# A change to a kernel

A Trainium2 kernel in raw Bass. Each change is traced through the code before it is run; then its result is given, and at the end why.

## The inputs

From the reference program:

~~~python
D_MODEL = 1024
BATCH = 1
SEQ = 256
DEPTH = 1
CHUNK = 64
CONV_CH = D_MODEL
CONV_K = 31
D_INNER = 2 * D_MODEL
HEAD_DIM = 64
N_HEADS = D_INNER // HEAD_DIM
N_GROUPS = 8
HEADS_PER_GROUP = N_HEADS // N_GROUPS
D_STATE = 128
SSM_CONV_K = 4
XBC_CH = D_INNER + 2 * N_GROUPS * D_STATE
FFN_HIDDEN = ((8 * D_MODEL // 3 + 255) // 256) * 256
RMS_EPS = 1e-6
LN_EPS = 1e-5
OFF_Z = 2 * CONV_CH
OFF_XBC = OFF_Z + D_INNER
OFF_DT = OFF_XBC + XBC_CH
OFF_GATE = OFF_DT + N_HEADS
IN_COLS = OFF_GATE + 2 * D_MODEL
LRU_HEADS = 16
LRU_HEAD_DIM = 64
D_LRU = LRU_HEADS * LRU_HEAD_DIM
SC_GROUPS = 8
SC_GROUP_DIM = 64
D_SC = SC_GROUPS * SC_GROUP_DIM
D_MIX = D_LRU + D_SC
D_IN = 2 * D_LRU + 3 * D_SC
LRU_CONV_WIDTH = 4
SC_CONV_WIDTH = 3
RG_C = 8.0
D_FF = 3 * D_MODEL
FFN_CONV_WIDTH = 3
EPS = 1e-6
_drawn_inputs = setup_inputs
def setup_inputs(seed=0):
    out = dict(first_inputs(seed))
    for name, value in second_inputs(seed + 1).items():
        if name != "x":
            out[name + "_2"] = value
    return out
def setup_inputs(seed=0):
    import zlib
    import numpy as np
    out = dict(_drawn_inputs(seed))
    spreads = {}
    factors = {'gate_b': 8.0,
     'glu_b': 4.783,
     'conv_ln_b': 5.726,
     'conv_pw_b': 3.452,
     'ssm_conv_b': 2.689,
     'norm1_g_2': 5.926,
     'lru_conv_b_2': 27.568,
     'lru_ba_2': 64.0,
     'lru_bx_2': 64.0,
     'norm2_g_2': 46.376,
     'final_g_2': 7.493}
    for name, (base, spread) in spreads.items():
        noise = np.random.default_rng([zlib.crc32(name.encode()), seed]).standard_normal(out[name].shape)
        drawn = base * np.exp(spread * noise) if base else spread * noise
        out[name] = jnp.asarray(drawn.astype(out[name].dtype))
    for name, factor in factors.items():
        out[name] = (out[name] * factor).astype(out[name].dtype)
    return out
~~~

## The kernel

This version passes the check below. Parts that the changes do not touch are left out, as marked.

~~~python
from contextlib import ExitStack
import numpy as np
import concourse.bass as bass
from concourse import mybir
F32 = mybir.dt.float32
F32R = mybir.dt.float32r
ALU = mybir.AluOpType
ACT = mybir.ActivationFunctionType
P = 128
T = 256
D = 1024
KD = D // P
TT = T // P
PIECE = 8 * P
RING = 8
LEAD = 6
PAIRS = RING // 2
CONV_K = 31
PAD = CONV_K - 1
GROUPS = 8
# ... lines 21 to 35 left out
RMS_EPS = 1e-6
LN_EPS = 1e-5
# ... lines 38 to 42 left out
GATES0 = LOOP0 + 8 * (GROUPS - 2)
TAIL0 = GATES0 + 2 * KD + 2
IN_AT, OUT_AT = (0, 1, 3, 4, 6, 7), (2, 5)
PW0 = TAIL0 + 2
MIX0 = PW0 + KD
UP1 = MIX0 + KD
# ... lines 49 to 80 left out
    def up(self, instruction):
        instruction.then_inc(self.sem, 1)
        self.n += 1
        return self.value()
# ... lines 85 to 89 left out
def hybrid_kernel(nc, x_in, weights, params_in, w_dt, lru_w, consts, out):
    cs_dram = nc.dram_tensor("cs_dram", [HEADS + HPG, T], F32).ap()
    stack = ExitStack()
    with stack:
        def sb(name, shape, dt=F32, scope=stack):
            return scope.enter_context(nc.sbuf_tensor(name, shape, dt))
        def sem(name):
            return stack.enter_context(nc.semaphore(name))
# ... lines 98 to 107 left out
        mean = sb("mean", [P, T])
        moment = sb("moment", [P, TT])
# ... lines 110 to 113 left out
        ones = cst[:, P:2 * P]
# ... lines 115 to 117 left out
        acc = sb("acc", [P, KD, T], scope=s1)
# ... lines 119 to 124 left out
        sq_wide = sb("sq_wide", [P, KD, PAD + T])
        m_wide = sb("m_wide", [P, KD, T])
# ... lines 127 to 139 left out
        part = sb("part", [P, 2, T], scope=s3)
# ... lines 141 to 161 left out
        lru_lo = sb("lru_lo", [P, KD, T], F32R, s6)
        s6.close()
        xp, rg = sq_wide, m_wide
        A = [stack.enter_context(nc.psum_tensor(f"A{i}", [P, 512], F32)) for i in range(4)]
        B = stack.enter_context(nc.psum_tensor("B", [P, 4, 512], F32))
        sums = A[3][:, 0:TT]
        rstd = A[3][:, T:2 * T]
        def acc_out(m):
            return B[:, m // 2, (m % 2) * T:(m % 2 + 1) * T]
        loaded = [sem(f"loaded{i}") for i in range(PAIRS)]
        x_loaded, const_loaded = sem("x_loaded"), sem("const_loaded")
        hi_ready, lo_ready, pieces_done = sem("hi_ready"), sem("lo_ready"), sem("pieces_done")
        pad_ready = sem("pad_ready")
        squares_ready, sums_ready = sem("squares_ready"), sem("sums_ready")
        mean_ready, scale_ready, rstd_ready = sem("mean_ready"), sem("scale_ready"), sem("rstd_ready")
        staged, stage_hi, operand_ready = sem("staged"), sem("stage_hi"), sem("operand_ready")
        act_steps, dve_steps = sem("act_steps"), sem("dve_steps")
# ... lines 179 to 189 left out
        conv_sum_ready, centred, conv_norm, mix_drained = (
            sem("conv_sum_ready"), sem("centred"), sem("conv_norm"), sem("mix_drained"))
        x_new, lru_w_loaded, c_ready, sp_exp = sem("x_new"), sem("lru_w_loaded"), sem("c_ready"), sem("sp_exp")
# ... lines 193 to 197 left out
        def col(name, c, n=1):
            return par[:, AT[name] + c:AT[name] + c + n]
# ... lines 200 to 203 left out
        def _(sp_):
# ... lines 205 to 211 left out
            with sp_.Fori(1, rounds) as r:
                for q in range(PAIRS):
                    sp_.wait_ge(lo_ready, r * RING + (2 * q + 2 - RING))
# ... lines 215 to 217 left out
            for q in range(rounds * PAIRS, PIECES // 2):
                s = q % PAIRS
                sp_.wait_ge(lo_ready, 2 * (q - PAIRS) + 2)
                sp_.dma_start(raw[:, 2 * s:2 * s + 2, :], weights[q]).then_inc(loaded[s], 16)
            for c in range(KD):
                sp_.wait_ge(out_ready, c + 1)
                sp_.dma_start(out[:, c, :], m_wide[:, c, :]).then_inc(stored, 16)
            sp_.wait_ge(stored, 16 * KD)
        @block.gpsimd
        def _(pool):
# ... lines 228 to 232 left out
            def rsqrt(n):
                pool.wait_ge(mean_ready, n)
                nc.gpsimd.tensor_tensor(scale[:, :], moment[:, :], half[:, :], ALU.pow).then_inc(scale_ready, 1)
            def split_lo(p, turn=0):
                s = p % RING
                pool.wait_ge(hi_ready, p + 1 + 8 * turn)
                nc.gpsimd.tensor_tensor(w_lo[:, s, :], raw[:, s, :], w_hi[:, s, :].bitcast(F32),
                                        ALU.subtract).then_inc(lo_ready, 1)
            rsqrt(1)
            pool.wait_ge(lo_ready, LEAD)
            for p in range(GLU0 + LEAD, TURN0 + LEAD):
                split_lo(p)
            for p in range(TURN0, LOOP0):
                split_lo(p + LEAD)
                if p == TURN0 + 4:
                    rsqrt(2)
            with pool.Fori(0, GROUPS - 2) as i:
                for n in range(8):
# ... lines 251 to 258 stand in the diff
            mm = nc.tensor.matmul
            def tile(slot, j, hi, lo, dst, first, last, free=False):
                wh = w_hi[:, slot, j * P:(j + 1) * P]
                wl = w_lo[:, slot, j * P:(j + 1) * P]
                mm(dst, wh, lo, start=first, stop=False, skip_group_check=free)
                mm(dst, wh, hi, start=False, stop=False, skip_group_check=free)
                return mm(dst, wl, hi, start=False, stop=last, skip_group_check=free)
            def chunk_piece(p, turn, dst, hi, lo, operand=0):
                pe.wait_ge(lo_ready, p + 1 + 8 * turn)
                for k in range(KD):
                    if operand:
                        pe.wait_ge(operand_ready, operand + k + 1)
                    ins = tile(p % RING, k, hi[:, k, :], lo[:, k, :], dst, k == 0, k == KD - 1)
                ins.then_inc(pieces_done, 1)
            def clear_accumulators():
# ... lines 274 to 280 stand in the diff
                            pe.wait_ge(squares_ready, n0 + c + 1)
                        ins = mm(sums[:, t:t + 1], src[:, c, t * P:(t + 1) * P], ones[:, 0:1], start=c == 0,
                                 stop=c == KD - 1)
                ins.then_inc(sums_ready, 1)
            def spread_scale(n):
                pe.wait_ge(scale_ready, n)
                for t in range(TT):
                    ins = mm(rstd[:, t * P:(t + 1) * P], scale[:, t:t + 1].to_broadcast([P, P]), ident, start=True,
                             stop=True)
                ins.then_inc(rstd_ready, 1)
            pe.wait_ge(const_loaded, 48)
            square_sums(acc, 0)
            spread_scale(1)
            for k in range(KD):
                pe.wait_ge(operand_ready, k + 1)
                ins = mm(A[2][0:HEADS, 0:T], wdt[:, k, :], acc[:, k, :], start=k == 0, stop=k == KD - 1)
            ins.then_inc(dt_raw_ready, 1)
            pe.wait_ge(pad_ready, 4)
            clear_accumulators()
            for c in range(KD):
                for j in range(2):
# ... lines 302 to 305 left out
                    chunk_piece(GLU0 + 2 * c + j, 0, A[2 * (c % 2) + j][:, 0:T], h_hi, h_lo)
# ... lines 307 to 309 left out
            for n, src in enumerate([dtw[0:HEADS, 0, 0:P], dtw[0:HEADS, 0, P:T], dtw[0:HEADS, 1, 0:P],
                                     dtw[0:HEADS, 1, P:T], dtw[0:HEADS, 2, 0:P]]):
                ins = nc.tensor.transpose(A[3][:, n * HEADS:(n + 1) * HEADS], src, ident[0:HEADS, 0:HEADS])
# ... lines 313 to 321 left out
            def cb(g):
# ... lines 323 to 325 left out
                mm(A[3][:, T:T + P], gb[:, 0, P:T], gb[:, 1, P:T], start=True, stop=True).then_inc(cb_ready, 1)
# ... lines 327 to 342 left out
            def y_sums(g):
# ... lines 344 to 348 left out
                ins.then_inc(sums_ready, 1)
            def y_scale(g):
                spread_scale(g + 2)
            def out_piece(p, turn, g, c):
                pe.wait_ge(lo_ready, p + 1 + 8 * turn)
# ... lines 354 to 358 left out
            def group_turn(g, base, t):
                for s in range(6):
                    single(base + IN_AT[s], 6 + s, t, g)
                    if s in (1, 3):
                        out_piece(base + OUT_AT[s // 2], t, g - 1, s // 2)
                    if s in chain:
                        chain[s](g)
# ... lines 366 to 369 left out
            with pe.Fori(0, GROUPS - 2) as i:
                group_turn(i + 1, LOOP0, i)
            g = GROUPS - 1
            for s in range(2 * KD):
                single(GATES0 + s + (s >= 2) + (s >= 4), 6 * GROUPS + s)
                if s in (1, 3):
                    out_piece(GATES0 + OUT_AT[s // 2], 0, g - 1, s // 2)
                if s in chain:
                    chain[s](g)
                if s == 8:
                    pe.wait_ge(scale_read, GROUPS + 1)
                    pe.wait_ge(conv_sum_ready, 1)
                    for c in range(KD):
                        ins = mm(A[3][:, 0:T], ones, acc[:, c, :], start=c == 0, stop=c == KD - 1)
# ... lines 384 to 390 stand in the diff
            for m in range(KD):
                if m < 3:
                    pe.wait_ge(drained, 6 * GROUPS + 2 * KD - 2 + m)
                else:
                    pe.wait_ge(mix_drained, m - 2)
                chunk_piece(PW0 + m, 0, ring_bank(64 + m), conv_hi, conv_lo, KD if m == 0 else 0)
            for m in range(KD):
                if m < 3:
                    pe.wait_ge(mix_drained, KD - 2 + m)
                else:
                    pe.wait_ge(squares_ready, 2 * KD + m - 2)
                chunk_piece(MIX0 + m, 0, ring_bank(72 + m), h_hi, h_lo, 2 * KD if m == 0 else 0)
            square_sums(sq_wide, 2 * KD)
            spread_scale(11)
            square_sums(sq_wide, 3 * KD)
            spread_scale(12)
            def up_pair(base, j, turn, read=None, n=None, first_operand=0):
                for half_ in range(2):
                    if n is not None:
                        pe.wait_ge(read, n)
                    chunk_piece(base + 2 * j + half_, turn, A[j % 2 * 2 + half_][:, 0:T], h_hi, h_lo,
                                first_operand if half_ == 0 else 0)
            up_pair(UP1, 0, 0, first_operand=3 * KD)
            up_pair(UP1, 1, 0)
            for j in range(2, 4):
                up_pair(UP1, j, 0, staged, STAGED_FFN1 + j - 1)
            with pe.Fori(1, UP1_TURNS) as i:
                for j in range(4):
                    up_pair(UP1, j, i, staged, i * 4 + (STAGED_FFN1 + j - 1))
            for j in range(UP1_TURNS * 4, KF):
                up_pair(UP1, j, 0, staged, STAGED_FFN1 + j - 1)
            def down_turns(p, turns, operand):
                with pe.Fori(0, turns) as i:
                    for m in range(KD):
                        pe.wait_ge(lo_ready, p + m + 1 + 8 * i)
# ... lines 426 to 435 left out
            for n in range(DOWN1_REST * KD):
                p = DOWN1 + 2 * KD + n // 8
                m, k = n // DOWN1_REST, n % DOWN1_REST
                if n % 8 == 0:
                    pe.wait_ge(lo_ready, p + 1)
                if m == 0:
                    pe.wait_ge(operand_ready, done1 + 2 * KD + k + 1)
                ins = tile(p % RING, n % 8, hid_hi[:, 2 * KD + k, :], hid_lo[:, 2 * KD + k, :], acc_out(m),
                           False, False, True)
                if n % 8 == 7:
                    ins.then_inc(pieces_done, 1)
            square_sums(sq_wide, 4 * KD)
            spread_scale(13)
            square_sums(sq_wide, 5 * KD)
            spread_scale(14)
            ops = done1 + KF
            def block_gates(c):
                pe.wait_ge(xp_ready, c + 1)
                if c == 0:
                    pe.wait_ge(lru_w_loaded, 16)
                if c >= 2:
                    pe.wait_ge(bd_drained, c - 1)
                mm(B[:, 2 * (c % 2), 0:T], bd[:, c, 0, :], xp[:, c, 0:T], start=True, stop=True)
                mm(B[:, 2 * (c % 2) + 1, 0:T], bd[:, c, 1, :], xp[:, c, 0:T], start=True,
                   stop=True).then_inc(bd_ready, 1)
            for c in range(KD):
                if c >= 3:
                    pe.wait_ge(copied, c - 2)
                chunk_piece(LRUX0 + c, 0, A[c % 3][:, 0:T], h_hi, h_lo, ops if c == 0 else 0)
# ... lines 465 to 484 left out
            for n in range(KSC * KD):
                p = OUT2 + n // 8
                m, k = n // KSC, n % KSC
                if n % 8 == 0:
                    pe.wait_ge(lo_ready, p + 1)
# ... lines 490 to 495 left out
            for m in range(KD):
                p = OUT2 + KSC + m
                pe.wait_ge(lo_ready, p + 1)
                for k in range(KD):
                    if m == 0:
                        pe.wait_ge(operand_ready, ops + k + 1)
                    ins = tile(p % RING, k, lru_hi[:, k, :], lru_lo[:, k, :], acc_out(m), False, False, True)
                ins.then_inc(pieces_done, 1)
            ops += KD
            square_sums(sq_wide, 6 * KD)
            spread_scale(15)
            up_pair(UP2, 0, 0, first_operand=ops)
            up_pair(UP2, 1, 0)
            for j in range(2, 4):
                up_pair(UP2, j, 0, pairs_drained, KD + j - 1)
            with pe.Fori(1, UP2_TURNS) as i:
                for j in range(4):
                    up_pair(UP2, j, i, pairs_drained, i * 4 + (KD + j - 1))
            clear_accumulators()
            down_turns(DOWN2, KF2 // 8, ops + KD)
            square_sums(sq_wide, 7 * KD)
            spread_scale(16)
        @block.scalar
        def _(act):
            F = nc.scalar.activation
            own = Count(act_steps)
            def split_hi(p, turn=0):
                if p >= PIECES:
# ... lines 524 to 530 left out
            def split_stage(n, dst, turn=0, per=0):
                act.wait_ge(staged, n + 1 + per * turn)
                F(dst, stage[:, n % 2, :], ACT.Copy).then_inc(stage_hi, 1)
            act.wait_ge(x_loaded, 16)
            for c in range(KD):
                F(acc[:, c, :], x[:, c, :], ACT.Square).then_inc(squares_ready, 1)
            for p in range(2):
                split_hi(p)
            for k in range(KD):
                act.wait_ge(staged, k + 1)
                F(h_hi[:, k, :], acc[:, k, :], ACT.Copy).then_inc(stage_hi, 1)
# ... lines 542 to 550 left out
            for c in range(KD):
# ... lines 552 to 556 left out
                F(stage2[:, c % 2, :], A[2 * (c % 2)][:, 0:T], ACT.Sigmoid,
                  bias=col("glu_b", KD + c)).then_inc(gate_ready, 1)
# ... lines 559 to 564 left out
            def load_csrow(g):
                at = slice(g * HPG, (g + 1) * HPG) if isinstance(g, int) else bass.ds(g * HPG, HPG)
                src = cs_dram[at, :]
                act.dma_start(csrow[:, :, :], src.partition_broadcast(P)).then_inc(csrow_loaded, 16)
# ... lines 569 to 608 left out
            def group_turn(g, base, t, at, count):
                left = list(range(count))
                def split():
                    if left:
                        split_hi(base + left.pop(0) + LEAD, t)
                silu_bc(g)
                split()
                drain_input(0, g, base + at[0], t)
                silu_x(g)
                split()
                drain_input(1, g, base + at[1], t)
                decays(g)
                split()
                if count == 8:
                    split()
                drain_input(2, g, base + at[2], t)
                split()
                drain_input(3, g, base + at[3], t)
                split()
                if count == 8:
                    split()
                y_squares(g)
                drain_input(4, g, base + at[4], t)
                exponents(g + 1)
                split()
                yn_high(g)
                drain_input(5, g, base + at[5], t)
                while left:
                    split()
            group_turn(0, TURN0, 0, range(6), 6)
            with act.Fori(0, GROUPS - 2) as i:
                own.enter(i, 3 * HPG)
                group_turn(i + 1, LOOP0, i, IN_AT, 8)
                own.leave(GROUPS - 2)
            g = GROUPS - 1
            act.wait_ge(csrow_loaded, 16 * (GROUPS + 1))
# ... lines 645 to 647 left out
            for s in range(2 * KD):
                p = GATES0 + s + (s >= 2) + (s >= 4)
                split_hi(p + LEAD)
                act.wait_ge(pieces_done, p + 1)
                F(gates[:, s, :], ring(s), ACT.Sigmoid, bias=col("gate_b", s)).then_inc(drained, 1)
                if s in (1, 3):
                    split_hi(p + 1 + LEAD)
                if s == 4:
                    y_squares(g)
# ... lines 657 to 664 stand in the diff
                if c >= 2:
                    act.wait_ge(operand_ready, KD + c - 1)
                n = own.up(F(stage[:, c % 2, :], acc[:, c, :], ACT.Silu, bias=col("conv_ln_b", c)))
                act.wait_ge(act_steps, n)
                F(conv_hi[:, c, :], stage[:, c % 2, :], ACT.Copy).then_inc(stage_hi, 1)
                if c == 3:
                    split_hi(TAIL0 + LEAD)
                if c == 7:
                    split_hi(TAIL0 + 1 + LEAD)
            staged_n = KD
            for m in range(KD):
                split_hi(PW0 + m + LEAD)
                split_stage(staged_n + m, h_hi[:, m, :])
            staged_n += KD
            def copy_and_square(src, dst_copy, dst_square):
                if dst_copy is not None:
                    F(dst_copy, src, ACT.Copy).then_inc(act_steps, 1)
                    own.n += 1
                F(dst_square, src, ACT.Square).then_inc(squares_ready, 1)
            for m in range(KD):
                split_hi(MIX0 + m + LEAD)
                act.wait_ge(pieces_done, MIX0 + m + 1)
                copy_and_square(A[(72 + m) % 3][:, 0:T], m_wide[:, m, :], sq_wide[:, m, 0:T])
            def residual_squares(n):
                for c in range(KD):
                    act.wait_ge(x_new, n + c + 1)
                    F(sq_wide[:, c, 0:T], x[:, c, :], ACT.Square).then_inc(squares_ready, 1)
# ... lines 692 to 695 left out
            def ffn_pair(p, turn, n, dst, dyn):
                split_hi(p + LEAD, turn)
                act.wait_ge(pieces_done, p + 1 + 8 * turn)
                F(stage2[:, (p // 2) % 2, :], A[(p // 2) % 2 * 2][:, 0:T], ACT.Silu).then_inc(gate_ready, 1)
                split_hi(p + 1 + LEAD, turn)
                act.wait_ge(staged, n + 1)
                F(dst, stage[:, (p // 2) % 2, :], ACT.Copy).then_inc(stage_hi, 1)
# ... lines 703 to 722 left out
            def lru_gates(c):
                act.wait_ge(bd_ready, c + 1)
                F(rg[:, c, :], B[:, 2 * (c % 2), 0:T], ACT.Sigmoid, bias=col("lru_ba_2", c)).then_inc(act_steps, 1)
                own.n += 1
                F(ig[:, c, :], B[:, 2 * (c % 2) + 1, 0:T], ACT.Sigmoid, bias=col("lru_bx_2", c)).then_inc(bd_drained, 1)
            for c in range(KD):
# ... lines 729 to 732 left out
                F(u2[:, c % 2, LRU_K - 1:], A[c % 3][:, 0:T], ACT.Copy).then_inc(copied, 1)
                if c >= 1:
                    lru_gates(c - 1)
            for n in range(3 * KSC):
                split_hi(SC0 + n + LEAD)
                k, j = n // 3, n % 3
                if j == 0:
# ... lines 740 to 742 left out
                    F(stage2[:, k % 2, :], A[n % 4][:, 0:T], ACT.Copy).then_inc(sc_copied, 1)
# ... lines 744 to 747 left out
                if n == 4:
                    act.wait_ge(c_ready, 1)
                    act.wait_ge(bd_drained, KD)
                    for c in range(KD):
                        last = own.up(F(a_t[:, c, :], rg[:, c, :], ACT.Exp, scale=sp[:, 7, c:c + 1]))
# ... lines 753 to 760 left out
            for c in range(KD):
# ... lines 762 to 765 left out
                F(stage2[:, c % 2, :], A[c % 4][:, 0:T], ACT.Gelu_apprx_tanh).then_inc(gelu_ready, 1)
# ... lines 767 to 774 left out
            def ffn2_pair(j, i):
                p = UP2 + 2 * j
                b = j % 2
                for half_, split in ((0, p), (1, p + 1)):
# ... lines 779 to 783 left out
                    F(tap[half_][:, b, :], A[2 * b + half_][:, 0:T], ACT.Identity, scale=w2).then_inc(tap_ready, 1)
# ... lines 785 to 798 left out
        def _(dve):
            V = nc.vector
            own = Count(dve_steps)
            def after(value):
                dve.wait_ge(dve_steps, value)
            def split_lo(p, turn=0):
                if p >= PIECES:
                    return
                s = p % RING
                dve.wait_ge(hi_ready, p + 1 + 8 * turn)
                V.tensor_tensor(w_lo[:, s, :], raw[:, s, :], w_hi[:, s, :].bitcast(F32), ALU.subtract).then_inc(lo_ready, 1)
            def operand_low(n, src, hi, lo):
                dve.wait_ge(stage_hi, n + 1)
                V.tensor_tensor(lo, src, hi.bitcast(F32), ALU.subtract).then_inc(operand_ready, 1)
            def mean_of(n, count, eps):
                dve.wait_ge(sums_ready, n)
                return V.tensor_scalar(moment[:, :], sums, 1.0 / count, eps, ALU.mult, ALU.add)
            def taps(c, ks, bias=None, fresh=True):
                dyn = not isinstance(c, int)
                def vs(k):
                    if dyn:
                        return v[:, bass.ds(c, 1), k:k + T].rearrange("p a t -> p (a t)")
                    return v[:, c, k:k + T]
                def w(k):
                    return dcol("conv_dw_w", c * CONV_K + k) if dyn else col("conv_dw_w", c * CONV_K + k)
                parts = (part[:, 0], part[:, 1])
                last = [None, None] if fresh else [own.value()] * 2
                for n, k in enumerate(ks):
                    dst = parts[n % 2]
                    if n < 2 and fresh:
                        b = bias if n == 0 else None
                        ins = V.tensor_scalar(dst, vs(k), w(k), b, ALU.mult,
                                              ALU.add if b is not None else ALU.bypass)
                    else:
                        after(last[n % 2])
                        ins = V.scalar_tensor_tensor(dst, vs(k), w(k), dst, ALU.mult, ALU.add)
                    last[n % 2] = own.up(ins)
                after(last[(len(ks) - 1) % 2])
                return own.value()
            def more_taps(c, ks):
                taps(c, ks, fresh=False)
            def add_parts(c, first=False):
                dyn = not isinstance(c, int)
                a = acc[:, bass.ds(c, 1), :].rearrange("p a t -> p (a t)") if dyn else acc[:, c, :]
                if first:
                    own.up(V.tensor_tensor(a, part[:, 0], part[:, 1], ALU.add))
                    return
                n = own.up(V.tensor_tensor(part[:, 0], part[:, 0], part[:, 1], ALU.add))
                after(n)
                n = own.up(V.tensor_tensor(a, a, part[:, 0], ALU.add))
                after(n)
            dve.wait_ge(x_loaded, 16)
            dve.wait_ge(const_loaded, 48)
            mean_of(1, D, RMS_EPS).then_inc(mean_ready, 1)
            dve.wait_ge(rstd_ready, 1)
            for k in range(KD):
                V.scalar_tensor_tensor(acc[:, k, :], x[:, k, :], col("mix_pre_g", k), rstd, ALU.mult,
                                       ALU.mult).then_inc(staged, 1)
            for k in range(KD):
                operand_low(k, acc[:, k, :], h_hi[:, k, :], h_lo[:, k, :])
            for p in range(LEAD):
                split_lo(p)
            def log1p_terms(e, t1, t2, t3, t4, dst):
                after(own.up(V.tensor_scalar(t1, e, 2.0, None, ALU.add)))
                after(own.up(V.reciprocal(t2, t1)))
                after(own.up(V.tensor_tensor(t3, e, t2, ALU.mult)))
                own.up(V.tensor_scalar(t1, t3, 2.0, None, ALU.mult))
                after(own.up(V.tensor_tensor(t4, t3, t3, ALU.mult)))
                after(own.up(V.tensor_scalar(t2, t4, 1.0 / 15, None, ALU.mult)))
                for d in (13, 11, 9, 7, 5, 3):
                    after(own.up(V.scalar_tensor_tensor(t2, t2, 1.0 / d, t4, ALU.add, ALU.mult)))
                after(own.up(V.scalar_tensor_tensor(dst, t2, 1.0, t1, ALU.add, ALU.mult)))
            dw = [gates[0:HEADS, j, :] for j in range(2 * KD)]
            dve.wait_ge(dt_raw_ready, 1)
            n = own.up(V.tensor_scalar(dw[3], A[2][0:HEADS, 0:T], par[0:HEADS, AT["dt_bias"]:AT["dt_bias"] + 1], None,
                                       ALU.add))
# ... lines 875 to 887 left out
            V.tensor_scalar(dw[2][:, 0:P], dw[1][:, 0:P], dw[1][:, P - 1:P], None,
                            ALU.subtract).then_inc(cs_ready, 1)
            GLU_TAPS, LOOP_TAPS = tuple(range(11)), tuple(range(11, CONV_K))
            dve.wait_ge(pad_ready, 4)
            for c in range(KD):
# ... lines 893 to 895 left out
                V.scalar_tensor_tensor(v[:, c, PAD:], A[2 * (c % 2) + 1][:, 0:T], col("glu_b", c), stage2[:, c % 2, :],
                                       ALU.add, ALU.mult).then_inc(pairs_drained, 1)
# ... lines 898 to 901 left out
            V.tensor_copy(tok[:, :, :], A[3][:, 0:5 * HEADS].rearrange("p (a b) -> p a b", a=5)).then_inc(scale_read, 1)
            def conv_inputs(g, js, drained_n):
                dyn = not isinstance(g, int)
                def w(j, k):
                    at = (g * 4 + j) * SSM_K + k
                    return dcol("ssm_conv_w", at) if dyn else col("ssm_conv_w", at)
                last = {}
                for k in range(SSM_K):
                    for j in js:
                        src = ubuf[:, j, k:k + T]
                        if k == 0:
                            dve.wait_ge(drained, drained_n + j + 1)
                            b = dcol("ssm_conv_b", g * 4 + j) if dyn else col("ssm_conv_b", g * 4 + j)
                            ins = V.tensor_scalar(gb[:, j, :], src, w(j, k), b, ALU.mult, ALU.add)
                        else:
                            after(last[j])
                            ins = V.scalar_tensor_tensor(gb[:, j, :], src, w(j, k), gb[:, j, :], ALU.mult, ALU.add)
                        if k < SSM_K - 1:
                            last[j] = own.up(ins)
                        else:
                            ins.then_inc(conv_ready, 1)
# ... lines 923 to 925 left out
            def masked_scores(g):
                dve.wait_ge(cb_ready, g + 1)
                V.tensor_tensor(cbm[:, :], A[3][:, 0:3 * P], mask, ALU.mult).then_inc(cb_used, 1)
            def x_by_dt(g):
                dve.wait_ge(xt_ready, g + 1)
                for t in range(TT):
                    ins = V.tensor_tensor(xdt[:, t, :, :], A[3][:, t * T:(t + 1) * T].rearrange("p (a b) -> p a b", a=HPG),
                                          heads(t, g).to_broadcast([P, HPG, HD]), ALU.mult)
                    ins.then_inc(xdt_ready, 1)
            def decayed_scores(g):
                dve.wait_ge(dec_ready, g + 1)
                dve.wait_ge(cb_used, g + 1)
                V.tensor_tensor(dec[:, :, :], dec[:, :, :], cbm[:, :].unsqueeze(1).to_broadcast([P, HPG, 3 * P]),
                                ALU.mult).then_inc(m_ready, 1)
            def y_gated(g):
                dyn = not isinstance(g, int)
                dve.wait_ge(y_ready, g + 1)
                for c in range(2):
                    d = dcol("d_skip", g * 2 + c) if dyn else col("d_skip", g * 2 + c)
                    own.up(V.scalar_tensor_tensor(y[:, c, :], gb[:, 2 + c, :], d, A[3][:, c * T:(c + 1) * T],
                                                  ALU.mult, ALU.add))
                after(own.value())
                dve.wait_ge(drained, g * 6 + 6)
                V.tensor_tensor(y[:, :, :], y[:, :, :], zs[:, :, :], ALU.mult).then_inc(yz_ready, 1)
            def y_mean(g):
                mean_of(g + 2, 2 * P, RMS_EPS).then_inc(mean_ready, 1)
            def y_normed(g):
                dyn = not isinstance(g, int)
                dve.wait_ge(rstd_ready, g + 2)
                for c in range(2):
                    w = dcol("ssm_norm_g", g * 2 + c) if dyn else col("ssm_norm_g", g * 2 + c)
                    ins = V.scalar_tensor_tensor(y[:, c, :], y[:, c, :], w, rstd, ALU.mult, ALU.mult)
                    if c == 0:
                        own.up(ins)
                ins.then_inc(scale_read, 1)
            def y_low(g):
                dve.wait_ge(ynhi_ready, g + 1)
                for c in range(2):
                    V.tensor_tensor(yn_lo[:, c, :], y[:, c, :], yn_hi[:, c, :].bitcast(F32),
# ... lines 965 to 973 stand in the diff
                decayed_scores(g)
                more_taps(g, LOOP_TAPS[6:12])
                y_gated(g)
                more_taps(g, LOOP_TAPS[12:16])
                y_mean(g)
                more_taps(g, LOOP_TAPS[16:])
                add_parts(g)
                y_normed(g)
            group_turn(0, True)
            with dve.Fori(0, GROUPS - 2) as i:
                own.enter(i, 4 * (SSM_K - 1) + len(LOOP_TAPS) + 2 + 2 + 1)
# ... lines 985 to 1038 stand in the diff
                                       ALU.add, ALU.mult).then_inc(mix_drained, 1)
                after(n)
                dve.wait_ge(mix_drained, m + 1)
                V.tensor_tensor(stage[:, m % 2, :], stage2[:, 0, :], stage2[:, 1, :], ALU.add).then_inc(staged, 1)
# ... lines 1043 to 1060 stand in the diff
                def low(k):
                    operand_low(hi_n + k, stage[:, k % 2, :], h_hi[:, k, :], h_lo[:, k, :])
                for k in range(KD):
                    if k >= 2:
                        dve.wait_ge(operand_ready, hi_n + k - 1)
                    V.scalar_tensor_tensor(stage[:, k % 2, :], x[:, k, :], col(gain, k), rstd, ALU.mult,
                                           ALU.mult).then_inc(staged, 1)
                    if k >= 1:
                        low(k - 1)
                low(KD - 1)
            dve.wait_ge(squares_ready, 3 * KD)
            residual_norm(12, 11, "mix_post_g")
# ... lines 1073 to 1078 stand in the diff
                dve.wait_ge(pieces_done, p + 2 + 8 * turn)
                dve.wait_ge(gate_ready, pair + (KD + 1))
                V.tensor_tensor(stage[:, b, :], stage2[:, b, :], A[2 * b + 1][:, 0:T], ALU.mult).then_inc(staged, 1)
                split_lo(p + 1 + LEAD, turn)
                dve.wait_ge(stage_hi, pair + (hi_n + 1))
                V.tensor_tensor(lo, stage[:, b, :], hi.bitcast(F32), ALU.subtract).then_inc(operand_ready, 1)
            with dve.Fori(0, UP1_TURNS) as i:
                for j in range(4):
                    at = bass.ds(i * 4 + j, 1)
                    ffn_pair(UP1 + 2 * j, i, i * 4 + j, hid_hi[:, at, :].rearrange("p a t -> p (a t)"),
                             hid_lo[:, at, :].rearrange("p a t -> p (a t)"))
            for j in range(4 * UP1_TURNS, KF):
                ffn_pair(UP1 + 2 * j, 0, j, hid_hi[:, j, :], hid_lo[:, j, :])
            hi_n += KF
            staged_n += KF
            for p in range(DOWN1, LRUX0):
                split_lo(p + LEAD)
            dve.wait_ge(squares_ready, 5 * KD)
# ... lines 1097 to 1125 left out
            for n_ in range(3 * KSC):
# ... lines 1127 to 1154 left out
                if n_ == 9:
                    dve.wait_ge(mult_ready, 1)
                    after(own.up(V.tensor_tensor(ig[:, :, :], ig[:, :, :], th[:, :, :], ALU.mult)))
                    for c in range(KD):
                        last = own.up(V.tensor_tensor_scan(xp[:, c, 0:T], a_t[:, c, :], ig[:, c, :], 0.0, ALU.mult,
# ... lines 1160 to 1174 left out
            def add_accumulated(p_last):
                for m in range(KD):
                    dve.wait_ge(pieces_done, p_last + (m | 1) + 1)
                    V.tensor_tensor(x[:, m, :], x[:, m, :], acc_out(m), ALU.add).then_inc(x_new, 1)
# ... lines 1179 to 1183 left out
            def ffn2_pair(j, i):
# ... lines 1185 to 1187 left out
                last = {}
                for k in (1, 0):
                    for half_ in range(2):
# ... lines 1191 to 1198 left out
                        if k == 1:
                            last[half_] = own.up(ins)
# ... lines 1201 to 1204 left out
                split_lo(p + 1 + LEAD, i)
# ... lines 1206 to 1210 left out
                V.tensor_tensor(hid_lo[:, at, :].rearrange("p a t -> p (a t)"), stage[:, b, :],
                                hid_hi[:, at, :].rearrange("p a t -> p (a t)").bitcast(F32),
                                ALU.subtract).then_inc(operand_ready, 1)
            with dve.Fori(0, UP2_TURNS) as i:
                own.enter(i, 8)
                for j in range(4):
                    ffn2_pair(j, i)
                own.leave(UP2_TURNS)
            for p in range(DOWN2, PIECES):
                split_lo(p + LEAD)
            add_accumulated(DOWN2 + 2 * KD)
            mean_of(17, D, RMS_EPS).then_inc(mean_ready, 1)
            dve.wait_ge(rstd_ready, 16)
            dve.wait_ge(x_new, 4 * KD)
            for c in range(KD):
                V.scalar_tensor_tensor(m_wide[:, c, :], x[:, c, :], col("final_g_2", c), rstd, ALU.mult,
                                       ALU.mult).then_inc(out_ready, 1)
def _pieces(w):
    m = w.shape[1] // P
    return [w[:, c * P:(c + 1) * P].reshape(8, P, P).transpose(1, 0, 2).reshape(P, PIECE) for c in range(m)]
def _tiles(w, ks, by_row=False):
    order = [(k, m) for k in ks for m in range(8)] if by_row else [(k, m) for m in range(8) for k in ks]
    cut = [w[k * P:(k + 1) * P, m * P:(m + 1) * P] for k, m in order]
    return [np.concatenate(cut[i:i + 8], axis=1) for i in range(0, len(cut), 8)]
def pack_weights(a):
# ... lines 1236 to 1239 left out
    def group(g):
        xbc = 2 * D + D_INNER
        s = chunk(w_in, xbc + D_INNER + g * P) + chunk(w_in, xbc + D_INNER + GROUPS * P + g * P)
        for base in (xbc, 2 * D):
# ... lines 1244 to 1268 left out
        for part in (1, 2, 0):
# ... lines 1270 to 1281 left out
def pack_params(a):
    def cols(v):
        return v.reshape(-1, P).T
    def taps(w):
        return w.reshape(w.shape[0], -1, P).transpose(2, 1, 0).reshape(P, -1)
    def grouped(w):
        t = w.reshape(w.shape[0], -1, P)
        nx = D_INNER // P
        order = [c for g in range(GROUPS) for c in (nx + g, nx + GROUPS + g, 2 * g, 2 * g + 1)]
# ... lines 1291 to 1301 left out
def kernel(**inputs):
# ... lines 1303 to 1323 left out
    args = [nc.dram_tensor(k, v.shape, mybir.dt.from_np(v.dtype), kind="ExternalInput").ap() for k, v in arrays.items()]
    args.append(nc.dram_tensor("out_0_dram", (P, KD, T), F32, kind="ExternalOutput").ap())
# ... lines 1326 to 1329 left out
~~~

## The check

Each version is built for the chip and then run in the instruction-level simulator with its race detector on. The run must end, and the outputs must be finite and agree with the reference within bounds. A version can fail by a data race, a semaphore race, a deadlock, NaN or inf, wrong values, a read of memory that it has not written, or a refusal by the build. The simulator fills memory that was never written with NaN and refuses most reads of bytes that still belong to an earlier tile. The race detector takes semaphore waits and drains, with what follows from them, as order. Queue order serves between TensorE's matmuls and transposes, except in the row-tile case below; on another engine it does not order a compute instruction's write after an earlier compute instruction's read, whatever the distance. It also counts as data races, when nothing orders them, two engines on one PSUM bank and 32-partition quadrant, reads included; two matmuls from different row tiles of one tiling mode into one bank and quadrant; and two Pool instructions in which different Q7 cores both read or both write the same 16 partitions, the cores being counted from each operand's start partition. A wait on an engine's compute instruction covers its earlier compute instructions. Most reads of SBUF or PSUM bytes last written under another tensor's name are refused, padding included.

## Change 1, to the kernel above

~~~diff
--- before.py
+++ after.py
@@ -251,8 +251,13 @@
                     split_lo(LOOP0 + n + LEAD, i)
                     if n == 5:
                         rsqrt(i + 3)
-            rsqrt(GROUPS + 1)
-            for n in range(10, 17):
+            for p in range(GATES0, UP1):
+                split_lo(p + LEAD)
+                if p == GATES0 + 7:
+                    rsqrt(GROUPS + 1)
+                if p == GATES0 + 14:
+                    rsqrt(10)
+            for n in range(11, 17):
                 rsqrt(n)
         @block.tensor
         def _(pe):
@@ -274,7 +279,7 @@
                 for b in range(4):
                     mm(B[:, b, :], zero[:, :], zero[:, :].unsqueeze(1).to_broadcast([P, 4, P]), start=True,
                        stop=False, skip_group_check=True)
-            def square_sums(src, n0):
+            def square_sums(src, n0, more=None):
                 for t in range(TT):
                     for c in range(KD):
                         if t == 0:
@@ -384,7 +389,7 @@
                     ins.then_inc(sums_ready, 1)
                 if s == 12:
                     square_sums(v, KD)
-                if s == 2 * KD - 1:
+                if s == 2 * KD - 2:
                     spread_scale(10)
             out_piece(TAIL0, 0, g, 0)
             out_piece(TAIL0 + 1, 0, g, 1)
@@ -657,8 +662,8 @@
                 if s == 7:
                     yn_high(g)
                 if s == 10:
-                    act.wait_ge(centred, 1)
                     for c in range(KD):
+                        act.wait_ge(centred, c + 1)
                         F(v[:, c, 0:T], acc[:, c, :], ACT.Square).then_inc(squares_ready, 1)
             for c in range(KD):
                 act.wait_ge(conv_norm, c + 1)
@@ -965,9 +970,9 @@
                                     ALU.subtract).then_inc(yn_ready, 1)
             def group_turn(g, first=False):
                 conv_inputs(g, (0, 1), g * 6)
-                conv_inputs(g, (2, 3), g * 6)
                 if not first:
                     y_low(g - 1)
+                conv_inputs(g, (2, 3), g * 6)
                 masked_scores(g)
                 taps(g, LOOP_TAPS[:6])
                 x_by_dt(g)
@@ -985,54 +990,24 @@
                 group_turn(i + 1)
                 own.leave(GROUPS - 2)
             g = GROUPS - 1
-            dve.wait_ge(lo_ready, GATES0 + LEAD)
-            conv_inputs(g, (0, 1), 6 * g)
-            conv_inputs(g, (2, 3), 6 * g)
-            y_low(g - 1)
-            for s in range(2 * KD):
-                split_lo(GATES0 + s + (s >= 2) + (s >= 4) + LEAD)
-                if s in (1, 3):
-                    split_lo(GATES0 + s + 1 + (s >= 2) + LEAD)
-                if s == 3:
-                    taps(g, LOOP_TAPS[:8])
-                if s == 5:
-                    more_taps(g, LOOP_TAPS[8:])
-                    n = own.up(V.tensor_tensor(part[:, 0], part[:, 0], part[:, 1], ALU.add))
-                    after(n)
-                    V.tensor_tensor(acc[:, g, :], acc[:, g, :], part[:, 0], ALU.add).then_inc(conv_sum_ready, 1)
-                if s == 1:
-                    masked_scores(g)
-                if s == 2:
-                    x_by_dt(g)
-                    decayed_scores(g)
-                if s == 4:
-                    y_gated(g)
-                if s == 5:
-                    y_mean(g)
-                if s == 6:
-                    y_normed(g)
-                if s == 7:
-                    y_low(g)
-                if s == 10:
-                    dve.wait_ge(sums_ready, 10)
-                    after(own.up(V.tensor_scalar(mean[:, :], A[3][:, 0:T], 1.0 / D, None, ALU.mult)))
-                    V.tensor_tensor(acc[:, :, :], acc[:, :, :], mean[:, :].unsqueeze(1).to_broadcast([P, KD, T]),
-                                    ALU.subtract).then_inc(centred, 1)
-                if s == 13:
-                    mean_of(11, D, LN_EPS).then_inc(mean_ready, 1)
+            group_turn(g)
+            y_low(g)
+            V.memset(part[:, 0], 0.0).then_inc(conv_sum_ready, 1)
+            dve.wait_ge(sums_ready, 10)
+            after(own.up(V.tensor_scalar(mean[:, :], A[3][:, 0:T], 1.0 / D, None, ALU.mult)))
+            for c in range(KD):
+                V.tensor_tensor(acc[:, c, :], acc[:, c, :], mean[:, :], ALU.subtract).then_inc(centred, 1)
+            mean_of(11, D, LN_EPS).then_inc(mean_ready, 1)
             dve.wait_ge(rstd_ready, 10)
             for c in range(KD):
                 V.scalar_tensor_tensor(acc[:, c, :], acc[:, c, :], col("conv_ln_g", c), rstd, ALU.mult,
                                        ALU.mult).then_inc(conv_norm, 1)
             for c in range(KD):
                 operand_low(KD + c, stage[:, c % 2, :], conv_hi[:, c, :], conv_lo[:, c, :])
-            split_lo(TAIL0 + LEAD)
-            split_lo(TAIL0 + 1 + LEAD)
             dve.wait_ge(pieces_done, PW0)
             staged_n = KD
             hi_n = 2 * KD
             for m in range(KD):
-                split_lo(PW0 + m + LEAD)
                 dve.wait_ge(pieces_done, PW0 + m + 1)
                 n = own.up(V.tensor_tensor(stage2[:, 0, :], acc_out(m), gates[:, KD + m, :], ALU.mult))
                 V.scalar_tensor_tensor(stage2[:, 1, :], A[(64 + m) % 3][:, 0:T], col("conv_pw_b", m), gates[:, m, :],
@@ -1043,18 +1018,18 @@
                 operand_low(hi_n + m, stage[:, m % 2, :], h_hi[:, m, :], h_lo[:, m, :])
             staged_n += KD
             hi_n += KD
-            for m in range(KD):
-                split_lo(MIX0 + m + LEAD)
             def residual_norm(sums_n, norm_n, gain):
                 mean_of(sums_n, D, RMS_EPS).then_inc(mean_ready, 1)
                 dve.wait_ge(rstd_ready, norm_n)
                 last = []
-                for c in range(KD):
-                    last.append(own.up(V.scalar_tensor_tensor(m_wide[:, c, :], m_wide[:, c, :], col(gain, c),
-                                                              rstd, ALU.mult, ALU.mult)))
-                for c in range(KD):
-                    after(last[c])
-                    V.tensor_tensor(x[:, c, :], x[:, c, :], m_wide[:, c, :], ALU.add).then_inc(x_new, 1)
+                for c in range(KD + 1):
+                    if c < KD:
+                        last.append(own.up(V.scalar_tensor_tensor(m_wide[:, c, :], m_wide[:, c, :], col(gain, c),
+                                                                  rstd, ALU.mult, ALU.mult)))
+                    if c:
+                        after(last[c - 1])
+                        V.tensor_tensor(x[:, c - 1, :], x[:, c - 1, :], m_wide[:, c - 1, :],
+                                        ALU.add).then_inc(x_new, 1)
             def normed_operand(sums_n, norm_n, gain, hi_n):
                 mean_of(sums_n, D, RMS_EPS).then_inc(mean_ready, 1)
                 dve.wait_ge(rstd_ready, norm_n)
@@ -1073,6 +1048,7 @@
             normed_operand(13, 12, "ffn_pre_g", hi_n)
             hi_n += KD
             staged_n += KD
+            dve.wait_ge(lo_ready, UP1 + LEAD)
             def ffn_pair(p, turn, pair, hi, lo):
                 b = (p // 2) % 2
                 split_lo(p + LEAD, turn)
~~~

### Trace

1. Hunks in order.
 - Pool: `split_lo(p + LEAD)` for p in GATES0..UP1-1, with `rsqrt(9)` after p = GATES0+7 and `rsqrt(10)` after p = GATES0+14, then 11..16. Touches `w_lo`, `raw`, `w_hi`, `hi_ready`, `lo_ready`, `moment`, `scale`.
 - PE: `square_sums` gains `more=None`.
 - PE: `spread_scale(10)` moves from s = 15 to s = 14 (bank A[3], columns T..2T).
 - ACT: one `centred` wait per chunk.
 - DVE: `y_low(g - 1)` moves between the two `conv_inputs` calls.
 - DVE: the unrolled last group becomes `group_turn(g)`, `y_low(g)`, a `memset` on `part[:, 0]` that raises `conv_sum_ready`, and a chunked mean subtraction; its `split_lo` calls go.
 - DVE: the PW and MIX `split_lo` calls go, and `residual_norm` interleaves its two loops (`m_wide`, `x`, `rstd` in A[3], `x_new`).
 - DVE: a new `wait_ge(lo_ready, UP1 + LEAD)`.

2. Piece counts. GATES0..UP1 is 18 + 2 + 8 + 8 = 36 pieces. Pool's loop used to end at piece GATES0+LEAD-1, so it now goes on with GATES0+6 and ends at UP1+5. `lo_ready` then stands at UP1+6, which is the value of the new DVE wait. DVE's next increment comes from `ffn_pair`, after that wait. The two engines' increments of `lo_ready` are ordered, so no semaphore race appears.

3. Can `rsqrt(9)` on Pool block the ring? It stands after `split_lo(GATES0+13)`. ACT issues that high split at s = 5 (p = GATES0+7), after `y_squares(g)` at s = 4. `mean_ready` 9 needs PE's group sums and DVE's `y_mean`. Pieces up to GATES0+13 already have their low halves, enough for singles through s = 11. The `chain` table is left out, but ACT calls `yn_high` at s = 7 and PE waits for `scale_read` 9 at s = 8, so this chain must end by then. No cycle is seen.

4. Can `rsqrt(10)` block it? It stands after `split_lo(GATES0+20)`, whose high half ACT makes at s = 12 (p = GATES0+14). PE runs `square_sums(v, KD)` at s = 12 and `spread_scale(10)` at s = 14, piece GATES0+16. Pieces to GATES0+20 are ready, so PE reaches s = 14 and waits for a Pool step that needs only `mean_ready` 10. That closes.

5. Does `conv_sum_ready` arrive? PE waits for it at s = 8. DVE raises it after `y_low(g)`, which waits for `ynhi_ready` 8 from ACT at s = 7. ACT there needs the piece of s = 7, which PE has done. The memset follows `add_parts`, whose last add is waited for by `after(n)`, so its write comes after the reads of `part`. A wait on the memset also covers the earlier `acc` writes. `scale_read` is 1 + 8 = 9, as PE expects.

6. Step counter in the last group. `group_turn` makes 12 + 20 + 2 + 2 + 1 steps, as `own.enter` gives for the loop; moving `y_low` adds none. `y_low` touches `y`, `yn_hi`, `yn_lo`, while `conv_inputs(g, (2, 3))` writes `gb[:, 2:4]`. Its wait is served by ACT's previous turn. No conflict.

7. Chunked `centred`. DVE subtracts using `mean` in SBUF and adds 1 per chunk. ACT waits for c + 1 before it squares chunk c into `v`. PE may start `square_sums(v, KD)` into A[3] while DVE subtracts later chunks. Is A[3] still read? Its only reader was the `mean` instruction, waited for by `after(...)` before any subtraction. DVE's remaining operands are all SBUF. Ordered.

8. `spread_scale(10)` one turn earlier. PE writes A[3] after `scale_ready` 10, which follows `mean_ready` 10, which follows DVE's read of `sums`. The singles use the three-bank ring. Ordered.

9. Waits lost with the removed splits. In the PW phase, DVE reads `gates`, written by ACT before its conv work; `operand_low(KD + c, ...)` waits for `stage_hi` raised later on ACT, which covers them. The overwrite of `stage` at m = 0 follows `pieces_done` PW0+1, whose PE piece waited for all of `operand_ready` KD+1..2*KD. `squares_ready` 3*KD covers the `m_wide` copies before `residual_norm`. These close.

10. `residual_norm`, first call (12, 11). New DVE order: m_wide 0; m_wide 1, x 0 (`x_new` 1); m_wide 2, x 1 (`x_new` 2); up to m_wide 7, x 6; then x 7. Each m_wide instruction reads `rstd`, which is `A[3][:, T:2 * T]`. Formerly all eight preceded the first `x_new`. Who may now enter A[3] early?

11. Following `x_new` 1: ACT in `residual_squares` does `act.wait_ge(x_new, n + c + 1)` and squares `x[:, 0, :]` into `sq_wide`, raising `squares_ready` to 3*KD + 1 = 25. PE, having finished `spread_scale(11)`, is at `square_sums(sq_wide, 3 * KD)`. Its loop body at t = 0, c = 0 waits only for `squares_ready` n0 + c + 1 = 25, then runs `mm(sums[:, t:t + 1], ...)` with `sums = A[3][:, 0:TT]`.

12. Does anything hold that matmul behind m_wide 2..7? The `x_new` 1 increment sits on x 0, which covers DVE's earlier instructions only: m_wide 0 and 1. m_wide 2 is issued after x 0 and waits for nothing from PE. At c = 1 PE again needs only x 1, with m_wide 3 still to come. So DVE reads of A[3] columns 256..511 and PE writes of A[3] column 0 are unordered, in one bank and over all four quadrants. The Trainium skill's PSUM page states that a TensorE write and a VectorE read in one bank and quadrant collide even on disjoint columns. The unused `more=None` adds no wait.

13. The other calls of `residual_norm` inherit the pattern wherever ACT squares `x` per chunk. The data path itself stays right: `after(last[c - 1])` orders each add behind its m_wide, and x 7 comes after all of them. The fault is the bank, not the values. The last hunk's wait is satisfied by Pool, which needs only high splits that ACT makes in the MIX loop.

14. Weighing. No cycle, count mismatch or unwritten read was found in the moved splits or in the last group. The interleaved `residual_norm` leaves a PE write and DVE reads of bank A[3] without order in the code itself, so the detector should report it whatever the timing. Forecast: a data race, a PSUM bank conflict between `square_sums(sq_wide, 3 * KD)` and the m_wide instructions that read `rstd`.

Verdict before the run: it fails with a data race (chance of passing: 4 in 100).

### Result

The version failed with a data race.

~~~text
PsumBankConflict: PSUM bank conflict (core 0): PE WRITE(A3) and the earlier DVE READ(A3) both use PSUM bank 3, partitions 0-31, and nothing orders them: the earlier instruction is DVE instruction #618 and engine PE is only synchronized with DVE instructions through #613.
Prior Instruction I-8114 : DVE TensorScalarPtr out=[dt.float32@m_wide_set+1024:[[2048, 128], [1, 256]]] in=[dt.float32@m_wide_set+1024:[[2048, 128], [1, 256]], dt.float32@par_set+516:[[782, 128], [1, 1]], dt.float32@A3_set+256:[[512, 128], [1, 256]]] op0=AluOpType.mult reverse0=False op1=AluOpType.mult reverse1=False apply_transpose=False is_tensor_scalar_addr=False is_scalar_tensor_tensor=True is_tensor_tensor_scan=False negate_second_output=False  update:S[dve_steps]++1
Current Instruction I-2471 :  PE Matmult wait:S[squares_ready]>=25 out=[dt.float32@A3_set:[[512, 128], [1, 1]]] in=[dt.float32@cst_set+128:[[640, 128], [1, 1]], dt.float32@sq_wide_set:[[2288, 128], [1, 128]]] start_tensor_calc=True stop_tensor_calc=False tile_size=(128, 128) tile_position=(0, 0) 
~~~

## Trying a fix

Step 12 found it: DVE #618 is a `m_wide` product reading `rstd` from `A3_set+256`, and PE's `squares_ready` >= 25 covers DVE only through #613. `more` becomes a wait on `x_new` for the whole set; the 5 * KD call likely needs the same after the second `residual_norm`.

~~~diff
--- before.py
+++ after.py
@@ -281,4 +281,6 @@
                        stop=False, skip_group_check=True)
             def square_sums(src, n0, more=None):
+                if more is not None:
+                    pe.wait_ge(x_new, more)
                 for t in range(TT):
                     for c in range(KD):
@@ -408,5 +410,5 @@
             square_sums(sq_wide, 2 * KD)
             spread_scale(11)
-            square_sums(sq_wide, 3 * KD)
+            square_sums(sq_wide, 3 * KD, KD)
             spread_scale(12)
             def up_pair(base, j, turn, read=None, n=None, first_operand=0):
@@ -452,5 +454,5 @@
             square_sums(sq_wide, 4 * KD)
             spread_scale(13)
-            square_sums(sq_wide, 5 * KD)
+            square_sums(sq_wide, 5 * KD, 2 * KD)
             spread_scale(14)
             ops = done1 + KF
~~~

The eighth add of each residual set follows all eight `rstd` reads on DVE, so PE enters A[3] only after them. Those adds need nothing later from PE, so no cycle arises. The count 2 * KD rests on two residual sets preceding the accumulated adds, which the final wait for 4 * KD supports. The remaining risk is a fault in the later phases, such as the handover of `lo_ready`, that the stop hid; it seems small. Chance of passing: 88 in 100.

The patched version passed the check.

The pass confirms that ordering the sums behind the residual set cures the fault; a chip run was not made. Given up is overlap: a set's first sum now waits for its eighth add, though `x_new` 7 already covers the eighth `rstd` read, so KD and 2 * KD are each one above the need. The second wait rests on the left-out second `residual_norm` call, and no run tested it alone.

## Why change 1 failed

The rule is the detector's, and the Trainium skill's PSUM page gives the same: two engines must not be in one bank and quadrant at once, disjoint columns included, and colliding reads mostly return wrong data. On a chip that would happen where the two accesses overlap in time; the version was not run there. Before the change, all eight `rstd` reads preceded the first `x_new`.

The trace in hindsight. The forecast was right, by the right cause; steps 10 to 12 decided it.

One false phrase, in step 13: Pool "needs only high splits that ACT makes in the MIX loop". The Pool loop covers 36 pieces, GATES0+6 to UP1+5; the MIX loop supplies the last 8, MIX0+6 to UP1+5. The others come from the gate, conv and PW loops, and Pool also waits for `mean_ready` 9 and 10.

Step 3 rested on the left-out `chain` table; step 11 on the left-out call of `residual_squares`, which the message bears out. The patched version leaves the moved splits and `rsqrt` calls as the change made them, and it passed, so their order holds in the simulator.

To carry over. When a loop is interleaved so that an increment is raised before the last access to a PSUM operand, follow that increment to the PSUM accesses, reads included, that it lets another engine make, and compare bank and 32-partition quadrant, not columns.
